# A change to a kernel

A Trainium2 kernel in raw Bass. Each change is traced through the code before it is run; then its result is given, and at the end why.

## The inputs

From the reference program:

~~~python
D_MODEL = 1024
BATCH = 1
SEQ = 1024
DEPTH = 2
DEC_BATCH = 1
DEC_SEQ = 32
PAST_LEN = 256
CHUNK = 64
N_AB_LAYERS = (DEPTH + 1) // 2
N_C_LAYERS = DEPTH // 2
A_WIDTH = D_MODEL // 2
B_WIDTH = D_MODEL // 2
B_GROUPS = 8
B_HEAD_DIM = B_WIDTH // B_GROUPS
GMLP_CHUNK = 128
CONV_A_WIDTH = 31
C_WIDTH = D_MODEL
CONV_C_WIDTH = 3
D_FF = 2816
CONV_F_WIDTH = 3
EPS = 1e-6
kernel_name = "hybrid_streaming_conv_gmlp_encoder_step"
_drawn_inputs = setup_inputs
def setup_inputs(seed: int = 0) -> dict:
    key = jax.random.key(seed)
    ks = jax.random.split(key, 24)
    nrm = jax.random.normal
    f32 = jnp.float32
    d = D_MODEL
    return {
        "x_prompt": nrm(ks[0], (BATCH, SEQ, d), f32),
        "x_sample": nrm(ks[1], (DEC_BATCH, DEC_SEQ, d), f32),
        "state_conv_a": 0.5 * nrm(ks[2], (N_AB_LAYERS, DEC_BATCH, CONV_A_WIDTH - 1, A_WIDTH), f32),
        "state_conv_c": nrm(ks[3], (N_C_LAYERS, DEC_BATCH, CONV_C_WIDTH - 1, C_WIDTH), f32),
        "state_ffn": nrm(ks[4], (DEPTH, DEC_BATCH, CONV_F_WIDTH - 1, D_FF), f32),
        "norm_mix": 1.0 + 0.05 * nrm(ks[5], (DEPTH, d), f32),
        "norm_ffn": 1.0 + 0.05 * nrm(ks[6], (DEPTH, d), f32),
        "norm_final": 1.0 + 0.05 * nrm(ks[7], (d,), f32),
        "w_in_ab": nrm(ks[8], (N_AB_LAYERS, d, 2 * A_WIDTH + 2 * B_WIDTH), f32) * d ** -0.5,
        "conv_a_w": nrm(ks[9], (N_AB_LAYERS, CONV_A_WIDTH, A_WIDTH), f32) * CONV_A_WIDTH ** -0.5,
        "conv_a_b": 0.02 * nrm(ks[10], (N_AB_LAYERS, A_WIDTH), f32),
        "ln_a_g": 1.0 + 0.05 * nrm(ks[11], (N_AB_LAYERS, A_WIDTH), f32),
        "ln_a_b": 0.02 * nrm(ks[12], (N_AB_LAYERS, A_WIDTH), f32),
        "ln_v_g": 1.0 + 0.05 * nrm(ks[13], (N_AB_LAYERS, B_WIDTH), f32),
        "ln_v_b": 0.02 * nrm(ks[14], (N_AB_LAYERS, B_WIDTH), f32),
        "ws_b": nrm(ks[15], (N_AB_LAYERS, B_GROUPS, GMLP_CHUNK, GMLP_CHUNK), f32) * GMLP_CHUNK ** -0.5,
        "bs_b": 1.0 + 0.05 * nrm(ks[16], (N_AB_LAYERS, B_GROUPS, GMLP_CHUNK), f32),
        "w_out_ab": nrm(ks[17], (N_AB_LAYERS, A_WIDTH + B_WIDTH, d), f32) * (A_WIDTH + B_WIDTH) ** -0.5,
        "w_in_c": nrm(ks[18], (N_C_LAYERS, d, 3 * C_WIDTH), f32) * d ** -0.5,
        "conv_c_w": nrm(ks[19], (N_C_LAYERS, CONV_C_WIDTH, C_WIDTH), f32) * CONV_C_WIDTH ** -0.5,
        "w_out_c": nrm(ks[20], (N_C_LAYERS, C_WIDTH, d), f32) * C_WIDTH ** -0.5,
        "w_up": nrm(ks[21], (DEPTH, d, 2 * D_FF), f32) * d ** -0.5,
        "conv_f_w": nrm(ks[22], (DEPTH, CONV_F_WIDTH, D_FF), f32) * CONV_F_WIDTH ** -0.5,
        "w_down": nrm(ks[23], (DEPTH, D_FF, d), f32) * D_FF ** -0.5,
    }
def setup_inputs(seed=0):
    import zlib
    import numpy as np
    out = dict(_drawn_inputs(seed))
    spreads = {}
    factors = {'conv_a_b': 2.819, 'ln_a_b': 5.895, 'ln_v_b': 3.01}
    for name, (base, spread) in spreads.items():
        noise = np.random.default_rng([zlib.crc32(name.encode()), seed]).standard_normal(out[name].shape)
        drawn = base * np.exp(spread * noise) if base else spread * noise
        out[name] = __import__('jax').numpy.asarray(drawn.astype(out[name].dtype))
    for name, factor in factors.items():
        out[name] = (out[name] * factor).astype(out[name].dtype)
    return out
~~~

## The kernel

This version passes the check below. Parts that the changes do not touch are left out, as marked.

~~~python
import numpy as np
import concourse.bass as bass
from concourse import mybir
from contextlib import ExitStack
F32 = mybir.dt.float32
F32R = mybir.dt.float32r
ALU = mybir.AluOpType
ACT = mybir.ActivationFunctionType
P = 128
D = 1024
SEQ = 1024
DEC = 32
DFF = 2816
AW = 512
TAPS_A = 31
EPS = 1e-6
KD = D // P
SAMPLE = SEQ
COLS = SEQ + DEC
# ... lines 20 to 28 left out
HA = TAPS_A - 1
A_COLS = HA + SEQ + HA + DEC
AO_COLS = A_COLS - HA
AO_SAMPLE = SEQ + HA
POOL_TAPS = 10
DVE_TAPS = TAPS_A - POOL_TAPS
_SIZES = [("gain", 5 * KD), ("conv_c_w", KD * 3), ("state_c", KD * 2), ("conv_f_w", 2 * FF_TILES * 3),
          ("state_f", 2 * FF_TILES * 2), ("conv_a_w", 4 * TAPS_A), ("conv_a_b", 4), ("ln_a_g", 4), ("ln_a_b", 4),
# ... lines 37 to 43 left out
AB_CONST = OFF["conv_a_w"]
# ... lines 45 to 64 left out
HALF_PROMPT = SEQ - HALF
# ... lines 66 to 116 left out
    after = []
# ... lines 118 to 143 left out
    at, after = DONE0[2], []
# ... lines 145 to 167 left out
def build(nc, x_in, slabs, consts_in, mix_in, bs_in, lnv_in, y_out, a_state, c_state, f_state, v_out):
    with ExitStack() as ctx:
# ... lines 170 to 175 left out
        def overlay(name, at, first, cols):
            return nc.alloc_sbuf_tensor_at(name, [P, cols], F32, offset=at + 4 * first)
        def sem(name):
            return ctx.enter_context(nc.semaphore(name))
        x, _ = place("x", KD * COLS)
        xs_hi, xs_hi_at = place("xs_hi", KP * KP_COLS, F32R)
        xs_lo, xs_lo_at = place("xs_lo", KP * KP_COLS, F32R)
        act_hi, act_hi_at = place("act_hi", 2 * COLS, F32R)
        act_lo, act_lo_at = place("act_lo", 2 * COLS, F32R)
        raw, _ = place("raw", 4 * SLAB + ENTRY)
        s1 = raw[:, 4 * SLAB:4 * SLAB + ENTRY]
        w_hi, _ = place("w_hi", RING * ENTRY, F32R)
        w_lo, _ = place("w_lo", RING * ENTRY, F32R)
        r_rows, _ = place("r_rows", COLS)
        sumsq = r_rows
        WORK = (GAP_COLS + 2) + GAP_COLS + 2 * COLS
        work, _ = place("work", WORK)
        const, _ = place("const", AB_CONST)
        ident, _ = place("ident", P)
        one, _ = place("one", 1)
        minus_half, _ = place("minus_half", FINAL_STATS)
        mean_sq, _ = place("mean_sq", FINAL_STATS)
        r_col, _ = place("r_col", FINAL_STATS)
        new_c, _ = place("new_c", KD * 4)
        new_f, _ = place("new_f", 2 * FF_TILES * 4)
        PLAIN = KD * COLS
        SLOT2 = (KP - 1) * KP_COLS + X_B21
        TAIL = SLOT2 - PLAIN
        tail_hi = overlay("tail_hi", xs_hi_at, PLAIN, TAIL)
        tail_lo = overlay("tail_lo", xs_lo_at, PLAIN, TAIL)
        end_squares = overlay("end_squares", xs_hi_at, 0, PLAIN)
        ab_at = [2 * A_COLS]
        def ab_small(buf, cols):
            at = ab_at[0]
            ab_at[0] = at + cols
            assert ab_at[0] <= TAIL
            return buf[:, at:at + cols]
        ab_const = ab_small(tail_hi, N_CONST - AB_CONST)
        bn = ab_small(tail_hi, ROW_TILES * 6)
        mv = ab_small(tail_hi, ROW_TILES * 2)
        var_eps = ab_small(tail_hi, ROW_TILES)
        rstd = ab_small(tail_hi, ROW_TILES)
        neg_mean = ab_small(tail_hi, ROW_TILES)
        mix_bias = ab_small(tail_hi, P + DEC)
# ... lines 220 to 226 stand in the diff
            return const[:, at:at + n] if at < AB_CONST else ab_const[:, at - AB_CONST:at - AB_CONST + n]
        x_t = x[:].rearrange("p (m n) -> p m n", m=KD)
        hi_t = xs_hi[:, 0:PLAIN].rearrange("p (m n) -> p m n", m=KD)
        lo_t = xs_lo[:, 0:PLAIN].rearrange("p (m n) -> p m n", m=KD)
        def act_slot(own, behind, slot):
            if slot < 2:
                return own[:, slot * COLS:(slot + 1) * COLS]
            return behind[:, SLOT2 + (slot - 2) * COLS:SLOT2 + (slot - 1) * COLS]
        ah = [act_slot(act_hi, xs_hi, i) for i in range(4)]
        al = [act_slot(act_lo, xs_lo, i) for i in range(4)]
        def chunk(c):
            return slice(CUTS[c], CUTS[c + 1])
        GW = GAP_COLS + 2
        conv_in = [work[:, 0:GW], tail_hi[:, 0:GW]]
        conv_out = [work[:, GW:GW + GAP_COLS], tail_hi[:, GW:GW + GAP_COLS]]
        at = GW + GAP_COLS
        prod = [work[:, at:at + COLS], work[:, at + COLS:at + 2 * COLS]]
        factor = conv_in[0][:, 2:2 + COLS]
        c_factor = [prod[1], tail_hi[:, 2 * GW:2 * GW + COLS]]
        c_prod = [prod[0], tail_lo[:, 0:COLS]]
        slots_hi = overlay("slots_hi", act_hi_at, 0, 2 * COLS)
        slots_lo = overlay("slots_lo", act_lo_at, 0, 2 * COLS)
        def quarter(buf, i):
            return buf[:, i * HALF:(i + 1) * HALF]
        t1 = [quarter(slots_hi, kp) for kp in range(KP)]
        t2 = [quarter(slots_lo, 0), prod[1][:, 0:HALF]] * 2
        t3 = [quarter(slots_lo, 1), prod[1][:, HALF:COLS]] * 2
        t4 = [quarter(slots_lo, 2), conv_out[0][:, 0:HALF], quarter(slots_lo, 2), quarter(slots_lo, 2)]
        b11 = [quarter(slots_lo, 3), conv_out[0][:, HALF:COLS]] * 2
        t_sq = [sumsq[:], conv_in[0][:, 0:COLS], conv_out[0][:, 0:COLS], prod[0], prod[1]]
        t_sq += t_sq[1:4]
        a_in = [(tail_hi, tail_lo)[c // 2][:, c % 2 * A_COLS:(c % 2 + 1) * A_COLS] for c in range(4)]
        a_out = [a[:, 0:AO_COLS] for a in a_in]
# ... lines 260 to 265 stand in the diff
        v_rows = x[:, 0:ROW_TILES * AW].rearrange("p (t f) -> p t f", t=ROW_TILES)
        at = ROW_TILES * AW
        mix_w = x[:, at:at + 8 * P].rearrange("p (g i) -> p g i", g=8)
        at += 8 * P
        mix_b = x[:, at:at + 4 * P].rearrange("p (c i) -> p c i", c=4)
        at += 4 * P
        lnv_g = x[0:DEC, at:at + AW]
        lnv_b = x[0:DEC, at + AW:at + 2 * AW]
        lnv = x[0:DEC, at:at + 2 * AW]
        assert at + 2 * AW <= KD * COLS - AO_COLS
        pool_sum = [x[:, KD * COLS - AO_COLS:KD * COLS], raw[:, 2 * SLAB + AO_COLS:2 * SLAB + 2 * AO_COLS]]
        def half(ap, i):
            return ap[:, i * HALF:(i + 1) * HALF]
        def xs(buf, kp, which, cols=HALF):
            at = kp * KP_COLS + which
            return buf[:, at:at + cols]
        def normed_tile(buf, m):
            return xs(buf, m // 2, X_B21 if m % 2 else X_B11, COLS)
        def ring(p, unit, i=0):
            at = pos_of(p, unit, i) % RING * ENTRY
            return slice(at, at + (ENTRY if unit[0] == "pair" else SLAB))
        def plain_ring(p, n):
            at = (POS0[p] + 2 * (n - SLAB0[p])) % RING * ENTRY
            return slice(at, at + SLAB)
        def raw_at(n):
            return raw[:, raw_slot(n) * SLAB:(raw_slot(n) + 1) * SLAB]
        def raw_half(n, i):
            at = raw_slot(n) * SLAB + i * ENTRY
            return raw[:, at:at + ENTRY]
        def entry(p, b, q, i):
            u, g = (slab_of(p, ("pair", b, q), n) for n in range(2))
            if ("pair", b, q) == FIRST:
                return raw_half((g, u)[i // 2], i % 2)
            return (raw_half(g, 0), raw_half(g, 1), raw_half(g, 0), raw_half(u, 0), s1, raw_half(u, 1),
                    raw_half(g, 1))[i]
        X_BANKS = (0, 6)
        Y_BANK, Z_BANK = 2, 4
        def halves_of(bank):
            return psum[:, bank:bank + 2, 0:PART]
        def two(ap):
            return ap.rearrange("p (c n) -> p c n", c=2)
        def next_pair(b, q):
            if q == 0:
                return b, 1
            return (b + 1, 0) if b + 1 < FF_BLOCKS else None
        gains_loaded = sem("gains_loaded")
        const_loaded = sem("const_loaded")
        ab_const_loaded = sem("ab_const_loaded")
        x_loaded = [sem(f"x_loaded{m}") for m in range(KD)]
        mix_loaded = sem("mix_loaded")
        raw_loaded = [sem(f"raw_loaded{i}") for i in range(4)]
        weights_hi = sem("weights_hi")
        weights_ready = sem("weights_ready")
        consts_made = sem("consts_made")
        pad_cleared = sem("pad_cleared")
        tile_done = sem("tile_done")
        tile_evacuated = sem("tile_evacuated")
        xg_hi_ready = sem("xg_hi_ready")
        xg_ready = sem("xg_ready")
        square_ready = sem("square_ready")
        squares_summed = sem("squares_summed")
        stats_ready = sem("stats_ready")
        mean_sq_ready = sem("mean_sq_ready")
        r_col_ready = sem("r_col_ready")
        r_spread = sem("r_spread")
        r_ready = sem("r_ready")
        state_saved = sem("state_saved")
        history_set = sem("history_set")
        conv_tap = sem("conv_tap")
        factor_ready = sem("factor_ready")
        product_done = sem("product_done")
        act_hi_ready = sem("act_hi_ready")
        act_ready = sem("act_ready")
        act_free = sem("act_free")
        sigmoid_done = sem("sigmoid_done")
        glu_written = sem("glu_written")
        a_tap = sem("a_tap")
        a_tap_product = sem("a_tap_product")
        a_pool_sum = sem("a_pool_sum")
        a_conv_done = sem("a_conv_done")
        a_acc_s = sem("a_acc_s")
        early_sum = sem("early_sum")
        v_evacuated = sem("v_evacuated")
        mix_bias_ready = sem("mix_bias_ready")
        mix_times_r = sem("mix_times_r")
        ln_spread = sem("ln_spread")
        ln_copied = sem("ln_copied")
        x_scaled = sem("x_scaled")
        y_ready_pool = sem("y_ready_pool")
        a_rows_ready = sem("a_rows_ready")
        row_stats = sem("row_stats")
        row_moments = sem("row_moments")
        var_eps_set = sem("var_eps_set")
        var_ready = sem("var_ready")
        rstd_ready = sem("rstd_ready")
        neg_mean_ready = sem("neg_mean_ready")
        v_ready = sem("v_ready")
        v_sample_ready = sem("v_sample_ready")
        mask_set = sem("mask_set")
        a_scaled = sem("a_scaled")
        a_scaled_pool = sem("a_scaled_pool")
        a_normed = sem("a_normed")
        a_silu_done = sem("a_silu_done")
        silu_done = sem("silu_done")
        y_ready = sem("y_ready")
        sums_ready = sem("sums_ready")
        b11_made = sem("b11_made")
        t_made = sem("t_made")
        t_hi = sem("t_hi")
        t1_hi = sem("t1_hi")
        t1_ready = sem("t1_ready")
        t2_ready = sem("t2_ready")
        t3_ready = sem("t3_ready")
        t4_ready = sem("t4_ready")
        part_copied = sem("part_copied")
        gate_scaled = sem("gate_scaled")
        up_scaled = sem("up_scaled")
        v_stored = sem("v_stored")
        stored = sem("stored")
        block = ctx.enter_context(nc.Block())
        @block.sync
        def _(sp):
            def load_slab(n):
                sp.dma_start(raw_at(n), slabs[n:n + 1, :, :].rearrange("s p n -> p (s n)")).then_inc(
                    raw_loaded[raw_slot(n)], 16)
            def load_slabs(first, end):
                for n in range(first, end):
# ... lines 393 to 442 left out
            for c in range(3):
                for first, end in ((0, 2), (2, DVE_Y), (DVE_Y, KD)):
                    if end <= DVE_Y:
                        sp.wait_ge(y_ready, DVE_Y * c + end)
# ... lines 447 to 449 left out
                    sp.dma_start(y_out[first * P:end * P, cols].rearrange("(m p) n -> p m n", p=P),
                                 x_t[:, first:end, cols]).then_inc(stored, 16)
            sp.wait_ge(stored, 16 * (3 + 9))
        @block.tensor
        def _(pe):
# ... lines 455 to 550 left out
            def a_rows(t):
# ... lines 552 to 556 left out
                at_col = t * P if t < 8 else AO_SAMPLE
                for c in range(4):
                    last = nc.tensor.transpose(psum[0:n, 6 + t % 2, c * P:(c + 1) * P],
                                               a_out[c][:, at_col:at_col + n], ident[:])
# ... lines 561 to 812 left out
        def _(pool):
# ... lines 814 to 820 left out
            def split_lo(step, slab, src):
                pool.wait_ge(weights_hi, step + 1)
                nc.gpsimd.tensor_tensor(w_lo[:, slab], src, w_hi[:, slab].bitcast(F32),
                                        ALU.subtract).then_inc(weights_ready, 1)
            def split_lo_halves(step, slab, src):
                pool.wait_ge(weights_hi, step + 1)
                a, b = slice(slab.start, slab.start + ENTRY), slice(slab.start + ENTRY, slab.stop)
                nc.gpsimd.tensor_tensor(w_lo[:, a], src[:, 0:ENTRY], w_hi[:, a].bitcast(F32), ALU.subtract)
                nc.gpsimd.tensor_tensor(w_lo[:, b], src[:, ENTRY:SLAB], w_hi[:, b].bitcast(F32),
# ... lines 830 to 835 left out
            def early_squares(k, p, m, parts=square, cols=slice(0, COLS)):
# ... lines 837 to 839 left out
                nc.gpsimd.tensor_tensor(sumsq[:, cols], (parts[0] if m == 1 else sumsq)[:, cols],
                                        parts[m][:, cols], ALU.add).then_inc(early_sum, 1)
# ... lines 842 to 845 left out
            def pool_taps(c, first, end):
                for i in range(first, end):
                    if i == 0:
                        continue
                    pool.wait_ge(a_tap_product, POOL_TAPS * c + i + 1)
                    if i == 1:
                        if c >= 2:
                            pool.wait_ge(a_conv_done, 2 * (c - 1))
                        a = tap_prod[(POOL_TAPS * c) % 2]
                    else:
                        pool.wait_ge(a_pool_sum, (POOL_TAPS - 1) * c + i - 1)
                        a = pool_sum[c % 2]
                    nc.gpsimd.tensor_tensor(pool_sum[c % 2], a, tap_prod[(POOL_TAPS * c + i) % 2],
                                            ALU.add).then_inc(a_pool_sum, 1)
# ... lines 860 to 898 left out
            for slot in range(2, 19):
                lo(0, slot + 1)
                for c, first, end in A_PLAN.get(slot, ()):
                    pool_taps(c, first, end)
# ... lines 903 to 906 left out
            for c in (2, 3):
                pool.wait_ge(ln_copied, 1)
                nc.gpsimd.tensor_tensor(a_out[c], a_out[c], tap_prod[0], ALU.mult).then_inc(a_scaled_pool, 1)
# ... lines 910 to 947 left out
        def _(act):
            def split_hi(p, n):
                act.wait_ge(raw_loaded[raw_slot(n)], LOADED[n])
                pos = POS0[p] + 2 * (n - SLAB0[p])
                if pos >= RING:
                    act.wait_ge(tile_done, RELEASED[pos + 1 - RING])
                nc.scalar.activation(w_hi[:, plain_ring(p, n)], raw_at(n), ACT.Copy).then_inc(weights_hi, 1)
            def down_hi(p, b, i):
                unit = ("down", b)
                n = slab_of(p, unit, i)
                act.wait_ge(raw_loaded[raw_slot(n)], LOADED[n])
                act.wait_ge(tile_done, RELEASED[pos_of(p, unit, i) + 1 - RING])
                nc.scalar.activation(w_hi[:, ring(p, unit, i)], raw_at(n), ACT.Copy).then_inc(weights_hi, 1)
            def entry_hi(p, b, q, *entries):
                unit = ("pair", b, q)
                sums = 4 * ((2 * FF_BLOCKS - 1) * (p // 2) + 2 * b + q - 1)
                for i in entries:
                    act.wait_ge(tile_done, RELEASED[pos_of(p, unit, i) - RING])
                    if i in (0, 5) or unit == FIRST:
                        n = slab_of(p, unit, 1 if i == 0 or i == 1 else 0)
                        act.wait_ge(raw_loaded[raw_slot(n)], LOADED[n])
                    elif i > 1:
                        act.wait_ge(sums_ready, sums + (3, 2, 1, 0, 4)[i - 2])
                    nc.scalar.activation(w_hi[:, ring(p, unit, i)], entry(p, b, q, i),
                                         ACT.Copy).then_inc(weights_hi, 1)
            def hi(n):
                split_hi(0, n)
            def xg_high(p, m):
                nc.scalar.activation(hi_t[:, m, :], x_t[:, m, :], ACT.Identity,
                                     scale=cst("gain", p * KD + m)).then_inc(xg_hi_ready, 1)
            def make_xg(p, m, read):
                act.wait_ge(tile_evacuated, read)
                xg_high(p, m)
                nc.scalar.activation(square[m], x_t[:, m, :], ACT.Square).then_inc(square_ready, 1)
            def tap_products(c, first, end):
                for i in range(first, end):
                    if i == 0:
                        act.wait_ge(ab_const_loaded, 16)
                        act.wait_ge(glu_written, 4 * (c + 2))
                    n = POOL_TAPS - 1
                    used = n * c - 1 if i == 0 else n * c if i == 1 else n * c + max(1, i - 2)
                    if used > 0:
                        act.wait_ge(a_pool_sum, used)
                    k = DVE_TAPS + i
                    nc.scalar.activation(tap_prod[(POOL_TAPS * c + i) % 2], a_in[c][:, k:k + AO_COLS], ACT.Identity,
                                         scale=cst("conv_a_w", c * TAPS_A + k)).then_inc(a_tap_product, 1)
            def sigmoid_gate(c):
                act.wait_ge(tile_evacuated, evacuated(JOB_A[c] + 1))
                nc.scalar.activation(tmp[1], tmp[1], ACT.Sigmoid).then_inc(sigmoid_done, 1)
            def first_squares(*tiles):
                for m in tiles:
                    nc.scalar.activation(square[m], x_t[:, m, :], ACT.Square).then_inc(square_ready, 1)
            act.wait_ge(consts_made, 3)
            nc.scalar.activation(var_eps, ones[:, 0:ROW_TILES], ACT.Copy).then_inc(var_eps_set, 1)
            hi(0)
            act.wait_ge(gains_loaded, 16)
            for m in range(KD):
                act.wait_ge(x_loaded[m], 16)
                xg_high(0, m)
                if m == 0:
                    first_squares(0)
                if m == 2:
                    first_squares(1)
                    hi(1)
                if m == 3:
                    first_squares(2)
            first_squares(*range(3, KD))
            hi(2)
            def v_out_of_psum(c):
                job = JOB_V[c]
                act.wait_ge(tile_done, job + 1)
                if c == 0:
                    act.wait_ge(glu_written, 16)
                if c >= 2:
                    act.wait_ge(tile_done, JOB_VT[c - 2] + 1)
                b = 3 * (job % 2)
                nc.scalar.activation(tmp[c % 2][:, 0:CUTS[2]].rearrange("p (c n) -> p c n", c=2),
                                     psum[:, b:b + 2, 0:CH], ACT.Copy)
                nc.scalar.activation(tmp[c % 2][:, chunk(2)], psum[:, b + 2, 0:REST],
                                     ACT.Copy).then_inc(v_evacuated, 1)
            def v_rows_out_of_psum(c):
                job = JOB_VT[c]
                s = 3 * (job % 2)
                act.wait_ge(tile_done, job + 1)
                nc.scalar.activation(v_rows[:, 0:8, c * P:(c + 1) * P],
                                     psum[:, s:s + 2, :].rearrange("p a (b f) -> p (a b) f", f=P), ACT.Copy)
                nc.scalar.activation(v_rows[0:DEC, 8, c * P:(c + 1) * P], psum[0:DEC, s + 2, 0:P],
                                     ACT.Copy).then_inc(v_evacuated, 1)
            def v_norm():
                act.wait_ge(neg_mean_ready, 1)
                for t in reversed(range(ROW_TILES)):
                    n = P if t < 8 else DEC
                    nc.scalar.activation(v_rows[0:n, t, :], v_rows[0:n, t, :], ACT.Identity,
                                         scale=rstd[0:n, t:t + 1],
                                         bias=neg_mean[0:n, t:t + 1]).then_inc(v_ready, 1)
            def b_hi(c):
                act.wait_ge(tile_evacuated, evacuated(JOB_S[c] + 1))
                nc.scalar.activation(ah[c], tmp[0], ACT.Copy).then_inc(act_hi_ready, 1)
            for slot in range(2, 19):
                if slot in (7, 8, 9, 10):
                    v_out_of_psum(slot - 7)
                if slot == 10:
                    v_rows_out_of_psum(2)
                hi(slot + 1)
                if slot in (2, 4, 6):
                    sigmoid_gate(slot // 2 - 1)
                if slot in (8, 9):
                    v_rows_out_of_psum(slot - 8)
                if slot == 10:
                    v_rows_out_of_psum(3)
                if slot == 12:
                    sigmoid_gate(3)
                if slot in (13, 14, 15, 16):
                    b_hi(slot - 13)
                for c, first, end in A_PLAN.get(slot, ()):
                    tap_products(c, first, end)
                if slot == 10:
                    v_norm()
            def ln_out_of_psum(n, b0):
                dst = tap_prod[n]
                act.wait_ge(ln_spread, n + 1)
                nc.scalar.activation(dst[:, 0:SEQ], psum[:, 6:8, :].rearrange("p a b -> p (a b)"), ACT.Copy)
                nc.scalar.activation(dst[:, AO_SAMPLE:AO_SAMPLE + DEC], psum[:, b0, CH + 2:CH + 2 + DEC],
                                     ACT.Copy).then_inc(ln_copied, 1)
            ln_out_of_psum(0, 0)
            hi(20)
            ln_out_of_psum(1, 3)
            def a_silu(c):
                act.wait_ge(a_normed, c + 1)
                nc.scalar.activation(a_out[c], a_out[c], ACT.Silu, scale=cst("ln_a_g", c),
                                     bias=cst("ln_a_b", c)).then_inc(a_silu_done, 1)
            a_silu(0)
            a_silu(1)
            for c in range(4):
                if 1 <= c <= 2:
                    a_silu(c + 1)
                act.wait_ge(a_silu_done, c + 1)
                if c < 3:
                    act.wait_ge(act_free, c + 1)
                else:
                    act.wait_ge(tile_done, JOB_DOWN_A)
                nc.scalar.activation(ah[c][:, 0:SEQ], a_out[c][:, 0:SEQ], ACT.Copy)
                nc.scalar.activation(ah[c][:, SAMPLE:SAMPLE + DEC], a_out[c][:, AO_SAMPLE:AO_SAMPLE + DEC],
                                     ACT.Copy).then_inc(act_hi_ready, 1)
            def last_down(p, n0, read):
                for m in range(KD):
                    if m in (0, 2, 4):
                        split_hi(p - 1, n0 + 1 + m // 2)
                    act.wait_ge(tile_evacuated, read(m))
                    nc.scalar.activation(normed_tile(xs_hi, m), x_t[:, m, :], ACT.Identity,
                                         scale=cst("gain", p * KD + m)).then_inc(xg_hi_ready, 1)
                    if m > 4:
                        act.wait_ge(early_sum, POOL_SUMS * p + m - 4)
                    nc.scalar.activation(t_sq[m], x_t[:, m, :], ACT.Square).then_inc(square_ready, 1)
                    if m == 5:
                        entry_hi(p, 0, 0, 0, 1)
                entry_hi(p, 0, 0, 2, 3)
            def make_b11(p, kp):
                s = p // 2
                if kp == 0:
                    act.wait_ge(tile_done, DONE0[p])
                elif kp == 1:
# ... lines 1110 to 1112 left out
                nc.scalar.activation(b11[kp], half(x_t[:, 2 * kp, :], 0), ACT.Identity,
                                     scale=cst("gain", p * KD + 2 * kp)).then_inc(b11_made, 1)
# ... lines 1115 to 1119 left out
            def first_pair(p):
# ... lines 1121 to 1133 left out
                nc.scalar.activation(g[:, at + PART:2 + SEQ], psum[:, Y_BANK + 1, 0:split],
# ... lines 1135 to 1154 left out
            def silu_gate(p, b, q):
# ... lines 1156 to 1158 left out
                nc.scalar.activation(factor[:, 0:SEQ], conv_out[0][:, 0:SEQ], ACT.Silu)
# ... lines 1160 to 1242 left out
            for c in range(3):
                cols = chunk(c)
                for m in range(KD):
# ... lines 1246 to 1248 left out
                    if m >= DVE_Y:
                        act.wait_ge(square_ready, KD * (4 + c) + m + 1)
                        nc.scalar.activation(x_t[:, m, cols], x_t[:, m, cols], ACT.Identity,
                                             scale=cst("gain", 4 * KD + m)).then_inc(x_scaled, 1)
        @block.vector
        def _(dve):
            def wide_banks(pset):
                return psum[:, 3 * pset:3 * pset + 2, 0:CH]
            def rest_bank(pset, at=0, end=REST):
                return psum[:, 3 * pset + 2, at:end]
# ... lines 1259 to 1265 left out
            def late_squares(k, p, m, parts=square, cols=slice(0, COLS)):
# ... lines 1267 to 1271 left out
                dve.tensor_tensor(part, part, parts[m][:, cols], ALU.add).then_inc(squares_summed, 1)
                if m == KD - 1:
                    dve.wait_ge(squares_summed, n + 3)
                    dve.wait_ge(early_sum, POOL_SUMS * (k + 1))
                    dve.tensor_tensor(sumsq[:, cols], sumsq[:, cols], part, ALU.add).then_inc(squares_summed, 1)
            def xg_low(p, m):
                dve.wait_ge(xg_hi_ready, KD * p + m + 1)
                dve.scalar_tensor_tensor(lo_t[:, m, :], x_t[:, m, :], cst("gain", p * KD + m),
                                         hi_t[:, m, :].bitcast(F32), ALU.mult,
                                         ALU.subtract).then_inc(xg_ready, 1)
            def add_down(done, before, pset, m, loaded=None):
# ... lines 1283 to 1286 left out
                dve.tensor_tensor(wide(x_t[:, m, :]), wide_banks(pset), wide(x_t[:, m, :]), ALU.add)
                dve.tensor_tensor(x_t[:, m, chunk(2)], rest_bank(pset), x_t[:, m, chunk(2)],
                                  ALU.add).then_inc(tile_evacuated, 1)
# ... lines 1290 to 1294 left out
                add_down(down_done(p, b, m), down_read(p, b, m) - 1, m % 2, m)
            def mean_square(p, sums):
                dve.wait_ge(stats_ready, p + 1)
                dve.tensor_scalar(mean_sq[:, 0:8], sums[:, 0:8], 1.0 / D, EPS, ALU.mult, ALU.add)
                dve.tensor_scalar(mean_sq[0:ROW_REST, 8:9], sums[0:ROW_REST, 8:9], 1.0 / D, EPS, ALU.mult,
                                  ALU.add).then_inc(mean_sq_ready, 1)
            def copy_r(p, rest):
                dve.wait_ge(r_spread, p + 1)
                dve.tensor_copy(r_rows[:, 0:1024], psum[:, 6:8, :].rearrange("p a b -> p (a b)")).then_inc(r_ready, 1)
                dve.tensor_copy(r_rows[:, 1024:COLS], rest).then_inc(r_ready, 1)
                dve.wait_ge(r_ready, 2 * (p + 1))
            def rms(p):
                mean_square(p, psum[:, 0, CH + 2:CH + 2 + ROW_TILES])
                copy_r(p, psum[:, 0, CH + 30:CH + 30 + ROW_REST])
            def conv_start(t, par, w_at, w_name, state_at, state_name, new, new_at):
                g = conv_in[par]
                last_frames = g[:, 992:GAP_COLS + 2].rearrange("p (a b) -> p a b", b=34)[:, :, 32:34]
                dve.tensor_scalar(new[:, new_at:new_at + 4].rearrange("p (a b) -> p a b", a=2), last_frames,
                                  1.0, None, ALU.mult).then_inc(state_saved, 1)
                dve.tensor_scalar(g[:, 2 + SEQ:2 + SEQ + GAP], cst(state_name, state_at, 2), 1.0, None,
                                  ALU.mult).then_inc(history_set, 1)
                dve.wait_ge(history_set, t + 1)
                dve.tensor_scalar(conv_out[par], g[:, 0:GAP_COLS], cst(w_name, w_at), None,
                                  ALU.mult).then_inc(conv_tap, 1)
            def conv_more(t, par, w_at, w_name, k):
                dve.wait_ge(conv_tap, t * 3 + k)
                dve.scalar_tensor_tensor(conv_out[par], conv_in[par][:, k:k + GAP_COLS], cst(w_name, w_at + k),
                                         conv_out[par], ALU.mult, ALU.add).then_inc(conv_tap, 1)
            def low(out, src, high):
                return dve.tensor_tensor(out, src, high.bitcast(F32), ALU.subtract)
            dve.wait_ge(gains_loaded, 16)
            dve.memset(mean_sq[:], 1.0)
            dve.memset(mv, 0.0).then_inc(pad_cleared, 1)
            for m in range(KD):
                xg_low(0, m)
            for m in range(5, KD):
                late_squares(0, 0, m)
            dve.wait_ge(squares_summed, DVE_SUMS)
            for c in range(4):
                dve.memset(a_in[c][:, 0:HA], 0.0).then_inc(glu_written, 1)
            dve.wait_ge(pad_cleared, 1)
            rms(0)
# ... lines 1337 to 1343 stand in the diff
                if k == 0:
                    dve.wait_ge(glu_written, 4 * (c + 2))
                    if c:
                        dve.wait_ge(a_conv_done, 2 * c)
                    b = cst("conv_a_b", c)
                    dve.tensor_scalar(conv_acc, src, w, b, ALU.mult, ALU.add).then_inc(a_tap, 1)
                    dve.tensor_scalar(acc_s, src_s, w, b, ALU.mult, ALU.add).then_inc(a_acc_s, 1)
                elif k < DVE_TAPS:
                    dve.wait_ge(a_tap, DVE_TAPS * c + k)
                    dve.scalar_tensor_tensor(conv_acc, src, w, conv_acc, ALU.mult, ALU.add).then_inc(a_tap, 1)
                    dve.wait_ge(a_acc_s, DVE_TAPS * c + k)
                    dve.scalar_tensor_tensor(acc_s, src_s, w, acc_s, ALU.mult, ALU.add).then_inc(a_acc_s, 1)
                else:
                    dve.wait_ge(a_tap, DVE_TAPS * (c + 1))
                    dve.wait_ge(a_acc_s, DVE_TAPS * (c + 1))
                    dve.wait_ge(a_pool_sum, (POOL_TAPS - 1) * (c + 1))
                    part = pool_sum[c % 2]
                    dve.tensor_tensor(a_out[c][:, 0:SEQ], conv_acc, part[:, 0:SEQ], ALU.add).then_inc(a_conv_done, 1)
                    dve.tensor_tensor(a_out[c][:, AO_SAMPLE:AO_SAMPLE + DEC], acc_s,
                                      part[:, AO_SAMPLE:AO_SAMPLE + DEC], ALU.add).then_inc(a_conv_done, 1)
            def taps(first, end):
                for step in range(first, end):
                    tap(step // (DVE_TAPS + 1), step % (DVE_TAPS + 1))
            def glu(c):
                a = a_in[c]
                dve.wait_ge(sigmoid_done, c + 1)
                dve.tensor_tensor(a[:, HA:HA + SEQ], tmp[0][:, 0:SEQ], tmp[1][:, 0:SEQ],
                                  ALU.mult).then_inc(glu_written, 1)
                dve.tensor_tensor(a[:, A_COLS - DEC:A_COLS], tmp[0][:, SAMPLE:SAMPLE + DEC],
                                  tmp[1][:, SAMPLE:SAMPLE + DEC], ALU.mult).then_inc(glu_written, 1)
                if c == 0:
                    dve.wait_ge(ab_const_loaded, 16)
                dve.tensor_copy(a[:, HA + SEQ:HA + SEQ + HA], cst("state_a", c * HA, HA)).then_inc(glu_written, 1)
                dve.wait_ge(glu_written, 4 + 4 * c + 3)
                last_frames = a[:, 992:A_COLS].rearrange("p (a b) -> p a b", b=62)[:, :, 32:62]
                dve.tensor_copy(new_a[:, c * 2 * HA:(c + 1) * 2 * HA].rearrange("p (a b) -> p a b", a=2),
                                last_frames).then_inc(glu_written, 1)
            mv_t = mv.rearrange("p (t s) -> p t s", s=2)
            def row_moment(seen, t, rows):
                n = P if t < 8 else DEC
                dve.bn_stats(bn[0:n, 6 * t:6 * t + 6], rows).then_inc(row_stats, 1)
                dve.wait_ge(row_stats, seen + 1)
                dve.bn_aggr(mv[0:n, 2 * t:2 * t + 2], bn[0:n, 6 * t:6 * t + 6]).then_inc(row_moments, 1)
            def neg_mean_rstd(n):
                dve.wait_ge(rstd_ready, n)
                dve.scalar_tensor_tensor(neg_mean, mv_t[:, :, 0], -1.0, rstd, ALU.mult,
                                         ALU.mult).then_inc(neg_mean_ready, 1)
            def v_statistics():
                dve.wait_ge(v_evacuated, 8)
                dve.wait_ge(var_eps_set, 1)
                for t in range(ROW_TILES):
                    row_moment(t, t, v_rows[0:P if t < 8 else DEC, t, :])
                dve.wait_ge(row_moments, ROW_TILES)
                dve.scalar_tensor_tensor(var_eps[:, 0:8], mean_sq[:, 0:8], EPS, mv_t[:, 0:8, 1], ALU.mult, ALU.add)
                dve.scalar_tensor_tensor(var_eps[0:DEC, 8:9], mean_sq[0:DEC, 8:9], EPS, mv_t[0:DEC, 8:9, 1],
                                         ALU.mult, ALU.add).then_inc(var_ready, 1)
            def v_sample():
                dve.wait_ge(v_ready, ROW_TILES)
                dve.wait_ge(mix_loaded, 48)
                dve.tensor_tensor(lnv_g, lnv_g, v_rows[0:DEC, 8, :], ALU.mult).then_inc(v_sample_ready, 1)
                dve.wait_ge(v_sample_ready, 1)
                dve.tensor_tensor(lnv_g, lnv_g, lnv_b, ALU.add).then_inc(v_sample_ready, 1)
            def mixed(c):
                s = 3 * (JOB_S[c] % 2)
                g, b = cst("ln_v_g", c), cst("ln_v_b", c)
                dve.wait_ge(tile_done, JOB_S[c] + 1)
                dve.scalar_tensor_tensor(mix_bias[:, 0:P], psum[:, s + 2, DEC:DEC + P], b, mix_b[:, c, :],
                                         ALU.mult, ALU.add).then_inc(mix_bias_ready, 1)
                dve.scalar_tensor_tensor(mix_bias[:, P:P + DEC], psum[:, s + 2, DEC + P:2 * DEC + P], b,
                                         mix_b[:, c, 0:DEC], ALU.mult, ALU.add).then_inc(mix_bias_ready, 1)
                dve.wait_ge(mix_bias_ready, 2 * (c + 1))
                dve.scalar_tensor_tensor(tmp[1][:, 0:SEQ].rearrange("p (n i) -> p n i", i=P),
                                         psum[:, s:s + 2, :].rearrange("p a (b i) -> p (a b) i", i=P), g,
                                         mix_bias[:, 0:P].rearrange("p (a i) -> p a i", a=1).to_broadcast([P, 8, P]),
                                         ALU.mult, ALU.add)
                dve.scalar_tensor_tensor(tmp[1][:, SAMPLE:SAMPLE + DEC], psum[:, s + 2, 0:DEC], g,
                                         mix_bias[:, P:P + DEC], ALU.mult, ALU.add).then_inc(tile_evacuated, 1)
# ... lines 1421 to 1469 left out
            taps(84, 4 * (DVE_TAPS + 1))
# ... lines 1471 to 1478 left out
            dve.tensor_scalar(var_eps, mv_t[:, :, 1], EPS, None, ALU.add).then_inc(var_ready, 1)
            neg_mean_rstd(2)
            def a_scale(c):
                dve.wait_ge(ln_copied, 1)
                dve.tensor_tensor(a_out[c], a_out[c], tap_prod[0], ALU.mult).then_inc(a_scaled, 1)
            def a_shift(c):
# ... lines 1485 to 1489 left out
                dve.tensor_tensor(a_out[c], a_out[c], tap_prod[1], ALU.add).then_inc(a_normed, 1)
            def a_low(c):
                dve.wait_ge(act_hi_ready, 4 + c + 1)
                low(al[c][:, 0:SEQ], a_out[c][:, 0:SEQ], ah[c][:, 0:SEQ])
                low(al[c][:, SAMPLE:SAMPLE + DEC], a_out[c][:, AO_SAMPLE:AO_SAMPLE + DEC],
# ... lines 1495 to 1508 left out
            def sums(p, b, q, which, s1_free=None):
# ... lines 1510 to 1513 left out
                if which == 1:
# ... lines 1515 to 1518 left out
                    dve.tensor_tensor(s1, a21, a22, ALU.add).then_inc(sums_ready, 1)
# ... lines 1520 to 1528 left out
            def normed_low(p, m):
                dve.wait_ge(xg_hi_ready, KD * p + m + 1)
                dve.scalar_tensor_tensor(normed_tile(xs_lo, m), x_t[:, m, :], cst("gain", p * KD + m),
                                         normed_tile(xs_hi, m).bitcast(F32), ALU.mult,
                                         ALU.subtract).then_inc(xg_ready, 1)
            def last_down(p, add):
                for m in range(KD):
                    add(m)
# ... lines 1537 to 1541 left out
            def combine(p, kp):
# ... lines 1543 to 1545 left out
                g_e, g_o = cst("gain", p * KD + 2 * kp), cst("gain", p * KD + 2 * kp + 1)
# ... lines 1547 to 1573 left out
            def first_pair(p):
# ... lines 1575 to 1588 left out
                dve.tensor_tensor(g[:, 2:2 + SEQ], g[:, 2:2 + SEQ], r_rows[:, 0:SEQ], ALU.mult).then_inc(tile_evacuated, 1)
# ... lines 1590 to 1604 left out
            def gate_second_half(p, b, q):
# ... lines 1606 to 1611 left out
                dve.tensor_tensor(g[:, at + PART:2 + SEQ], psum[:, x_bank + 1, 0:split],
                                  r_rows[:, HALF + PART:SEQ], ALU.mult)
# ... lines 1614 to 1628 left out
            def pair(p, at):
# ... lines 1630 to 1651 left out
                dve.tensor_tensor(two(g0), halves_of(Y_BANK), two(half(prod[q], 1)),
                                  ALU.add).then_inc(tile_evacuated, 1)
# ... lines 1654 to 1659 left out
                dve.tensor_tensor(two(half(prod[q], 1)), halves_of(x_bank), two(half(prod[q], 1)),
                                  ALU.add).then_inc(tile_evacuated, 1)
                dve.wait_ge(tile_done, group_done(p, b, q, 5))
                dve.tensor_tensor(two(half(prod[q], 0)), halves_of(Z_BANK), two(half(prod[q], 0)),
                                  ALU.add).then_inc(tile_evacuated, 1)
# ... lines 1665 to 1715 left out
            def c_tile(job, c):
# ... lines 1717 to 1722 left out
                dve.tensor_tensor(conv_in[par][:, 2:2 + SEQ], f[:, 0:SEQ], pr[:, 0:SEQ], ALU.mult)
# ... lines 1724 to 1732 left out
                dve.tensor_tensor(pr[:, 0:SEQ], pr[:, 0:SEQ], conv_out[par][:, 0:SEQ], ALU.mult)
# ... lines 1734 to 1754 left out
            def chunk_add(c, m):
# ... lines 1756 to 1759 left out
                dve.tensor_tensor(x_t[:, m, cols], psum[:, n % 6, 0:CUTS[c + 1] - CUTS[c]], x_t[:, m, cols],
                                  ALU.add).then_inc(tile_evacuated, 1)
            def chunk_mean_square(c):
# ... lines 1763 to 1765 left out
                dve.tensor_scalar(mean_sq[0:rows, n], psum[0:rows, 7, n], 1.0 / D, EPS, ALU.mult,
                                  ALU.add).then_inc(mean_sq_ready, 1)
# ... lines 1768 to 1771 left out
            def chunk_y(c, first, end):
                cols = chunk(c)
                for m in range(first, end):
                    dve.scalar_tensor_tensor(x_t[:, m, cols], x_t[:, m, cols], cst("gain", 4 * KD + m),
# ... lines 1776 to 1800 left out
def _pack(inputs):
# ... lines 1802 to 1807 left out
    xt[:, 0:SEQ] = i["x_prompt"][0].T
# ... lines 1809 to 1844 left out
    parts = {
# ... lines 1846 to 1849 left out
        "conv_a_w": cols(i["conv_a_w"][0]), "conv_a_b": cols(i["conv_a_b"][0]),
# ... lines 1851 to 1862 left out
def kernel(**inputs):
# ... lines 1864 to 1879 left out
    y_prompt = np.ascontiguousarray(y[:, 0:SEQ].T)[None]
# ... lines 1881 to 1889 left out
~~~

## The check

Each version is built for the chip and then run in the instruction-level simulator with its race detector on. The run must end, and the outputs must be finite and agree with the reference within bounds. A version can fail by a data race, a semaphore race, a deadlock, NaN or inf, wrong values, a read of memory that it has not written, or a refusal by the build. The simulator fills memory that was never written with NaN and refuses most reads of bytes that still belong to an earlier tile.

## Change 1, to the kernel above

~~~diff
--- before.py
+++ after.py
@@ -220,7 +220,6 @@
         ones = ab_small(tail_hi, 64)
         ab_at[0] = 2 * A_COLS
         new_a = ab_small(tail_lo, 4 * 2 * HA)
-        conv_s = ab_small(tail_lo, 4 * DEC)
         psum = ctx.enter_context(nc.psum_tensor("psum", [P, 8, 512], F32))
         def cst(name, at, n=1):
             at += OFF[name]
@@ -260,6 +259,7 @@
         tmp = [work[:, i * COLS:(i + 1) * COLS] for i in range(2)]
         tap_prod = [raw[:, 2 * SLAB:2 * SLAB + AO_COLS], work[:, 2 * COLS:2 * COLS + AO_COLS]]
         conv_acc = psum[:, 6:8, :].rearrange("p a b -> p (a b)")
+        conv_acc_s = psum[:, 5, 448:448 + DEC]
         square = [work[:, m * COLS:(m + 1) * COLS] for m in range(4)]
         square += [t[:, i * COLS:(i + 1) * COLS] for t in (tail_hi, tail_lo) for i in range(2)]
         end_square = [end_squares[:, m * COLS:(m + 1) * COLS] for m in range(KD)]
@@ -1337,7 +1337,7 @@
             def ab_times_r(job, out):
                 times_r(job + 1, job % 2, out)
             def tap(c, k):
-                acc_s = conv_s[:, c * DEC:(c + 1) * DEC]
+                acc_s = conv_acc_s
                 if k < DVE_TAPS:
                     w = cst("conv_a_w", c * TAPS_A + k)
                     src, src_s = a_in[c][:, k:k + SEQ], a_in[c][:, AO_SAMPLE + k:AO_SAMPLE + k + DEC]
~~~

### Trace

1. The hunks in order.
 - Hunk 1 drops `conv_s = ab_small(tail_lo, 4 * DEC)`, 128 fp32 columns of SBUF behind `new_a`.
 - Hunk 2 adds `conv_acc_s = psum[:, 5, 448:448 + DEC]`, bank 5, columns 448 to 479, all 128 partitions.
 - Hunk 3 makes `acc_s` in `tap(c, k)` that one slice for every c, where it was a separate slice per c. No semaphore or wait changes.

2. Space and bounds. Removing 512 bytes per partition from the `ab_small` cursor only loosens `assert ab_at[0] <= TAIL`. Columns 448 to 479 end below 512, so the slice stays inside the bank. Every printed use of `conv_s` is replaced.

3. Operand legality.
 - k=0: `tensor_scalar(acc_s, src_s, w, b, ...)` reads SBUF and writes fp32 to PSUM.
 - k=1..20: `scalar_tensor_tensor(acc_s, src_s, w, acc_s, ...)` has one SBUF and one PSUM tensor input.
 - k=21: `tensor_tensor(a_out[c][...], acc_s, part[...])` has one PSUM input, since `part` is `pool_sum` in SBUF.
 The Trainium skill's page "PSUM — Partial Sum Buffer" allows VectorE at most one PSUM tensor input and 4-byte writes. All three forms are legal.

4. Does one slice shared by four c values lose data? For c=1, k=0 waits `a_conv_done, 2 * c` = 2, reached only once both final adds of c=0 have completed. For c=3 it waits for 6. Within c=0, k=1 waits `a_acc_s` 1, k=20 waits 20, and the final add waits 21. For c=3, k=20 waits 63+20=83 and the final waits 84. The reuse is ordered, and k=0 writes all 32 columns before any read.

5. Who else uses bank 5? `rest_bank(pset)` is `psum[:, 3 * pset + 2, at:end]`, so pset 1 gives bank 5. `add_down` evacuates it with `m % 2`, and `times_r(job + 1, job % 2, out)` picks the pset by job parity. In `v_out_of_psum`, `b = 3 * (job % 2)` makes ScalarE read `psum[:, b + 2, 0:REST]`, bank 5 for an odd job. `v_rows_out_of_psum` and `mixed` have the same parity form. Every odd job therefore has TensorE write into bank 5, including partitions shared with the accumulator.

6. Do the bytes meet? REST and CH are in omitted lines. The printed `CH + 30:CH + 30 + ROW_REST` keeps CH low enough to leave a margin in its bank, so a job's output may well stop below column 448. Byte overlap cannot be settled. Disjoint columns do not settle safety either: the same skill page says any two of TensorE write, ScalarE access and VectorE access on one bank and quadrant at once raise a collision, disjoint columns included.

7. Is there an order between the taps and the odd jobs? The tap waits are `glu_written`, `a_conv_done`, `a_tap`, `a_acc_s` and `a_pool_sum`. None follows `tile_done`, so no tap waits for a bank 5 matmul to finish. In reverse, the printed signals that release a pset are `tile_evacuated` and, for v, `v_evacuated`; those are raised by evacuations and cover no tap that VectorE issues after them, while the small accumulator's writes raise only `a_acc_s`. The PE body is mostly omitted, so a wait there on `a_acc_s` cannot be excluded by sight, but the diff adds none, and in the old code that semaphore concerned SBUF alone.

8. Do they coincide in time? ScalarE's slot loop runs over slots 2 to 18 and issues `tap_products` from `A_PLAN`, beside `v_out_of_psum` in slots 7 to 10 and `b_hi` in 13 to 16. The c=0 convolution can start after `glu_written` 8. It has 21 accumulator operations over 1024 columns plus 21 over 32, and c=1..3 repeat that, 84 small operations in all. Over the same slots the weight slabs `hi(slot + 1)` feed TensorE jobs, and successive jobs alternate banks 0 to 2 and 3 to 5. A middle trip, c=1 k=10, reads and writes bank 5 after `a_acc_s` 31, while an odd job may be accumulating there.

9. ScalarE gives a second pairing. Four v jobs are copied out across slots 7 to 10, and an odd one reads bank 5 after only `tile_done` for the job. The DVE tap writes bank 5 with no wait on `v_evacuated`. `conv_acc` used banks 6 and 7, outside both psets, and the former `conv_s` was SBUF, so this hazard is new.

10. Weighing. Operand rules, initialization and reuse close. The unordered sharing of bank 5 between VectorE taps and TensorE job writes, and ScalarE copies too, does not. Wrong values would need byte overlap and would come behind it. No wait is removed or added, so deadlock is unlikely. The forecast is a PSUM bank conflict reported as a data race.

Verdict before the run: it fails with a data race (chance of passing: 12 in 100).

### Result

The version failed with a data race.

~~~text
PsumBankConflict: PSUM bank conflict (core 0): PE WRITE(psum) and the earlier DVE WRITE(psum) both use PSUM bank 5, partitions 0-31, and nothing orders them: the earlier instruction is DVE instruction #36 and engine PE is only synchronized with DVE instructions through #26.
Prior Instruction I-19890 : DVE TensorScalarPtr wait:S[a_acc_s]>=2 out=[dt.float32@psum_set+3008:[[4096, 128], [1, 32]]] in=[dt.float32@tail_hi_67_set+1056:[[3696, 128], [1, 32]], dt.float32@tail_hi_67_set+2234:[[3696, 128], [1, 1]], dt.float32@psum_set+3008:[[4096, 128], [1, 32]]] op0=AluOpType.mult reverse0=False op1=AluOpType.add reverse1=False apply_transpose=False is_tensor_scalar_addr=False is_scalar_tensor_tensor=True is_tensor_tensor_scan=False negate_second_output=False  update:S[a_acc_s]++1
Current Instruction I-760 :  PE Matmult out=[dt.float32@psum_set+2560:[[4096, 128], [1, 352]]] in=[dt.float32r@xs_hi_50_set+704:[[14784, 128], [1, 352]], dt.float32r@w_hi_55_set+1024:[[2048, 128], [1, 128]]] start_tensor_calc=True stop_tensor_calc=False tile_size=(128, 128) tile_position=(0, 0) 
~~~

## Why change 1 failed

Another version passed the same check. Against the failing version (the hunks that bear on the fault; 3 others are left out):

~~~diff
--- before.py
+++ after.py
@@ -218,8 +218,11 @@
         neg_mean = ab_small(tail_hi, ROW_TILES)
         mix_bias = ab_small(tail_hi, P + DEC)
         ones = ab_small(tail_hi, 64)
+        s_prod_hi = ab_small(tail_hi, DVE_TAPS * DEC)
         ab_at[0] = 2 * A_COLS
         new_a = ab_small(tail_lo, 4 * 2 * HA)
+        conv_s = ab_small(tail_lo, DEC)
+        s_prod = [ab_small(tail_lo, DVE_TAPS * DEC), s_prod_hi]
         psum = ctx.enter_context(nc.psum_tensor("psum", [P, 8, 512], F32))
         def cst(name, at, n=1):
             at += OFF[name]
@@ -259,7 +262,6 @@
         tmp = [work[:, i * COLS:(i + 1) * COLS] for i in range(2)]
         tap_prod = [raw[:, 2 * SLAB:2 * SLAB + AO_COLS], work[:, 2 * COLS:2 * COLS + AO_COLS]]
         conv_acc = psum[:, 6:8, :].rearrange("p a b -> p (a b)")
-        conv_acc_s = psum[:, 5, 448:448 + DEC]
         square = [work[:, m * COLS:(m + 1) * COLS] for m in range(4)]
         square += [t[:, i * COLS:(i + 1) * COLS] for t in (tail_hi, tail_lo) for i in range(2)]
         end_square = [end_squares[:, m * COLS:(m + 1) * COLS] for m in range(KD)]
@@ -1337,29 +1354,28 @@
             def ab_times_r(job, out):
                 times_r(job + 1, job % 2, out)
             def tap(c, k):
-                acc_s = conv_acc_s
                 if k < DVE_TAPS:
                     w = cst("conv_a_w", c * TAPS_A + k)
-                    src, src_s = a_in[c][:, k:k + SEQ], a_in[c][:, AO_SAMPLE + k:AO_SAMPLE + k + DEC]
+                    src = a_in[c][:, k:k + SEQ]
                 if k == 0:
                     dve.wait_ge(glu_written, 4 * (c + 2))
                     if c:
                         dve.wait_ge(a_conv_done, 2 * c)
                     b = cst("conv_a_b", c)
                     dve.tensor_scalar(conv_acc, src, w, b, ALU.mult, ALU.add).then_inc(a_tap, 1)
-                    dve.tensor_scalar(acc_s, src_s, w, b, ALU.mult, ALU.add).then_inc(a_acc_s, 1)
                 elif k < DVE_TAPS:
                     dve.wait_ge(a_tap, DVE_TAPS * c + k)
                     dve.scalar_tensor_tensor(conv_acc, src, w, conv_acc, ALU.mult, ALU.add).then_inc(a_tap, 1)
-                    dve.wait_ge(a_acc_s, DVE_TAPS * c + k)
-                    dve.scalar_tensor_tensor(acc_s, src_s, w, acc_s, ALU.mult, ALU.add).then_inc(a_acc_s, 1)
                 else:
+                    dve.wait_ge(s_product, DVE_TAPS * (c + 1))
+                    dve.tensor_reduce(conv_s, s_prod[c % 2].rearrange("p (k n) -> p n k", k=DVE_TAPS),
+                                      mybir.AxisListType.X, ALU.add).then_inc(a_acc_s, 1)
                     dve.wait_ge(a_tap, DVE_TAPS * (c + 1))
-                    dve.wait_ge(a_acc_s, DVE_TAPS * (c + 1))
+                    dve.wait_ge(a_acc_s, c + 1)
                     dve.wait_ge(a_pool_sum, (POOL_TAPS - 1) * (c + 1))
                     part = pool_sum[c % 2]
                     dve.tensor_tensor(a_out[c][:, 0:SEQ], conv_acc, part[:, 0:SEQ], ALU.add).then_inc(a_conv_done, 1)
-                    dve.tensor_tensor(a_out[c][:, AO_SAMPLE:AO_SAMPLE + DEC], acc_s,
+                    dve.tensor_tensor(a_out[c][:, AO_SAMPLE:AO_SAMPLE + DEC], conv_s,
                                       part[:, AO_SAMPLE:AO_SAMPLE + DEC], ALU.add).then_inc(a_conv_done, 1)
             def taps(first, end):
                 for step in range(first, end):
~~~

`conv_acc_s = psum[:, 5, 448:448 + DEC]` puts the sample accumulator in bank 5, which odd jobs use: `rest_bank` gives `3 * pset + 2` = 5 for pset 1. The message's DVE offset 3008 is 5 * 512 + 448, its input offset 1056 is 1024 + 30 + 2, and its wait is `a_acc_s` 2, so it is tap c=0, k=2. Matmult I-760 writes offset 2560 = 5 * 512, 352 columns. The columns (0 to 351, 448 to 479) are disjoint, but bank and partitions 0-31 are shared. PE is ordered only after DVE #26; this tap is #36.

The deciding rule is in the message and in the PSUM page of the Trainium skill: two engines must be kept apart by bank × quadrant, disjoint columns included.

The first kernel was protected because `conv_s` lay in SBUF. The repair deletes `conv_acc_s`, places `conv_s` and `s_prod` in SBUF, and has `tap` reduce into `conv_s`, so no tap touches bank 5. That cures the cause.

A chip would be harmed when the two accesses overlap in time (not run): the skill page gives a `PSUM_COLLISION` error and a colliding VectorE write mostly dropped. The trace's second pairing, ScalarE copies against taps in bank 5, is also absent from the passing version.

The trace in hindsight. The forecast was right. Steps 5 to 7 decided it: bank parity, the rule for disjoint columns, and no added wait.

Step 7 is false in "None follows `tile_done`": `glu_written` follows `sigmoid_done`, which waits on `tile_evacuated`, so earlier jobs are ordered first. That chain holds back no later odd job. Step 9 is also inexact in "after only `tile_done`": `v_out_of_psum` waits for `glu_written` 16 as well at c=0, and for the `tile_done` of `JOB_VT[c - 2]` at c=2 and 3, though neither covers all the taps. The other recounted numbers stand: `a_conv_done` 2 and 6, `a_acc_s` 31, 83 and 84.

The result settles two doubts: bytes do not overlap for the named pair, and the omitted PE waits order PE, at that matmul, only through DVE #26. The timing in step 8 rested on the left-out `A_PLAN` and job tables, and step 9 on an unprinted `JOB_V`; no run shows the ScalarE pairing.

To carry over. When an accumulator moves from SBUF into spare columns of a PSUM bank, list every engine that touches that bank and quadrant and find a wait in both directions, because free columns give no protection.
